# A change to a kernel

A Trainium2 kernel in raw Bass. Each change is traced through the code before it is run; then its result is given, and at the end why.

## The inputs

From the reference program:

~~~python
D_MODEL = 1024
BATCH = 1
SEQ = 512
DEPTH = 2
CTX_LEN = 256
GRID_W = 64
EPS = 1e-6
FOURIER_GROUPS = 4
FOURIER_GD = 64
FOURIER_W = FOURIER_GROUPS * FOURIER_GD
ATT_HEADS = 8
ATT_KV_HEADS = 2
ATT_GROUP = ATT_HEADS // ATT_KV_HEADS
HEAD_DIM = 64
ATT_W = ATT_HEADS * HEAD_DIM
ATT_KV_W = ATT_KV_HEADS * HEAD_DIM
HG_HEADS = 4
HG_DK = 64
HG_DV = 64
HG_W = HG_HEADS * HG_DK
MIX_W = FOURIER_W + ATT_W + HG_W
OFF_FOURIER = 0
OFF_Q = OFF_FOURIER + FOURIER_W
OFF_K = OFF_Q + ATT_W
OFF_V = OFF_K + ATT_KV_W
OFF_FF = OFF_V + ATT_KV_W
OFF_FB = OFF_FF + HG_W
OFF_I = OFF_FB + HG_W
OFF_HQ = OFF_I + HG_W
OFF_G = OFF_HQ + HG_W
PROJ_W = OFF_G + HG_W
D_FF = -(-8 * D_MODEL // (3 * 256)) * 256
ROPE_THETA = 10000.0
Q_BLOCK = 128
HG_CHUNK = 64
N_EVEN = (DEPTH + 1) // 2
N_ODD = DEPTH // 2
D_FF_2 = 2816
NORM_EPS = 1e-6
ATTN_HEADS = 8
ATTN_WIDTH = ATTN_HEADS * HEAD_DIM
ROT_DIM = HEAD_DIM // 4
ROPE_THETA_2 = 500000.0
MOBA_BLOCK = 256
MOBA_TOPK = 3
MOBA_Q_CHUNK = 32
def setup_inputs(seed=0):
    out = dict(first_inputs(seed))
    for name, value in second_inputs(seed + 1).items():
        if name != "x":
            out[name + "_2"] = value
    return out
def setup_inputs(seed=0):
    import zlib
    import numpy as np
    out = dict(_drawn_inputs(seed))
    spreads = {}
    factors = {'q_norm': 8.0,
     'k_norm': 8.0,
     'hg_norm': 4.688,
     'lru_gate_a_b_2': 39.458,
     'lru_gate_x_b_2': 8.0}
    for name, (base, spread) in spreads.items():
        noise = np.random.default_rng([zlib.crc32(name.encode()), seed]).standard_normal(out[name].shape)
        drawn = base * np.exp(spread * noise) if base else spread * noise
        out[name] = __import__('jax').numpy.asarray(drawn.astype(out[name].dtype))
    for name, factor in factors.items():
        out[name] = (out[name] * factor).astype(out[name].dtype)
    return out
~~~

## The kernel

This version passes the check below. Parts that the changes do not touch are left out, as marked.

~~~python
from contextlib import ExitStack
import numpy as np
import concourse.bass as bass
from concourse import mybir
F32 = mybir.dt.float32
F32R = mybir.dt.float32r
U8 = mybir.dt.uint8
ALU = mybir.AluOpType
ACT = mybir.ActivationFunctionType
AX_X = mybir.AxisListType.X
P = 128
D = 1024
NC = D // P
SEQ, CTX = 512, 256
TOK = SEQ + CTX
BANK = 512
DEPTH = 2
HD = 64
DFF = 2816
GROUPS = [8, 8, 6]
PANEL = NC * 2 * P
EPS = 1e-6
MOD = 6 * NC
SH_A, SC_A, G_A, SH_F, SC_F, G_F = (NC * j for j in range(6))
UF, UQ, UK, UV, UFF, UFB, UI, UHQ, UG, UN = 0, 2, 6, 7, 8, 10, 12, 14, 16, 18
LEVELS = 7
SCALE = HD ** -0.5
NEG = -1e30
# ... lines 29 to 38 left out
COL, NCOL = column_map()
class Ticket:
    def __init__(self, sem, c, k=0, i=None):
        self.sem, self.c, self.k, self.i = sem, c, k, i
    def value(self):
        return self.i * self.k + self.c if self.k else self.c
    def at(self, step):
        return Ticket(self.sem, self.c + self.k * step)
class Carry:
    def __init__(self, book):
        self.t, self.stamp = [], None
        book.carries.append(self)
        self.book = book
    def set(self, *t):
        self.t, self.stamp = list(t), self.book.loop
    def add(self, *t):
        if self.stamp is not self.book.loop:
            self.t = []
        self.t, self.stamp = self.t + list(t), self.book.loop
# ... lines 58 to 71 stand in the diff
        final = {c: list(c.t) for c in self.carries if c.stamp is loop}
        for c, t, stamp in before:
# ... lines 74 to 86 stand in the diff
            for e in self.engines:
                e.flush()
        self.loop = None
        for c in self.carries:
            if c.stamp is loop:
# ... lines 92 to 107 stand in the diff
            elif inc:
                ins.then_inc(self.sem, 1)
        if sem is not None or not inc:
            return None
        self.n += 1
# ... lines 113 to 119 stand in the diff
        for t in tickets:
            if t is None:
                continue
            seen = self.near.get(t.sem) if t.k else self.known.get(t.sem)
            if t.k and (seen is None or seen[0] is not self.book.loop or seen[1] < t.c) or \
                    not t.k and (seen is None or seen < t.c):
                self.pending.append(t)
                if t.k:
                    self.near[t.sem] = (self.book.loop, t.c)
                else:
                    self.known[t.sem] = t.c
    def flush(self, fence=False):
        for t in self.pending:
            self.e.wait_ge(t.sem, t.value())
        if fence and any(t.k for t in self.pending):
            self.e.nop(nofuse=True)
        self.pending = []
    def take(self, carry):
        loop = self.book.loop
        if loop is None or carry.stamp is loop:
            self.wait(*carry.t)
        elif self.book.dry:
            loop["guards"].append((self, carry))
        elif carry in loop["final"]:
            self.wait(*[Ticket(t.sem, t.c - loop["per"][t.sem], loop["per"][t.sem], loop["i"])
                        if t.sem in loop["per"] else t for t in loop["final"][carry]])
        else:
# ... lines 147 to 157 stand in the diff
            return scope.enter_context(nc.sbuf_tensor(name, shape, dt))
        def semaphore(name):
            return stack.enter_context(nc.semaphore(name))
        book = Book(nc)
# ... lines 162 to 173 stand in the diff
        WL = [sb(f"WL{s}", [P, NC, 2 * P], F32R) for s in range(2)]
        C = sb("C", [P, NCOL])
# ... lines 176 to 186 stand in the diff
        def load(eng, *pairs):
            sem = semaphore(f"load_{loads[0]}")
            loads[0] += 1
            eng.flush()
            for dst, src in pairs:
                eng.e.dma_start(dst, src).then_inc(sem, 16)
            return Ticket(sem, 16 * len(pairs))
        def col(name, j=0, n=1):
            return C[:, ds(COL[name] + j, n)]
        def everyone(*engines):
            return [Ticket(e.sem, e.n) for e in (engines or (T, A, V, G))]
        for s in range(2):
            SP.dma_start(raw[:, s, :], panels[s]).then_inc(raw_in[s], 16)
        with nc.sync.Fori(1, n_panels // 2) as i:
            for s in range(2):
                SP.wait_ge(low_done, i * 2 + (s - 1))
# ... lines 203 to 208 stand in the diff
        def split(offset=0):
            n = split_n[0] + offset
            loop = book.loop
            k, i = (1, loop["i"]) if loop else (0, None)
            s = n % 2
            A.wait(Ticket(raw_in[s], 16 * (n // 2 + 1), 16 * k, i))
            A.take(used[s])
            A.do(ac.activation, WH[s].rearrange("p k n -> p (k n)"), raw[:, s, :], ACT.Copy, sem=high_done)
# ... lines 217 to 223 stand in the diff
            k2, i = (2, loop["i"]) if loop else (0, None)
            if not last:
# ... lines 226 to 231 stand in the diff
                    T.take(bank[2 + j])
                for k in range(nk):
                    T.wait(*ready(k))
# ... lines 235 to 243 left out
                    bank[2 + j].set(t)
# ... lines 245 to 251 stand in the diff
                    panel(u, nk, rhs, ready, ctx, epilogue, first + u, False)
# ... lines 253 to 260 stand in the diff
                panel(0, nk, rhs, ready, ctx, epilogue, first + 2 * pairs + u, final and u == left - 1)
# ... lines 262 to 290 stand in the diff
            return t
        def normed(XH, XL, ctx, gain, shift, free):
# ... lines 293 to 316 left out
        def split_chunks(XH, XL, src, n, ctx, src_ready, free):
            tickets = []
# ... lines 319 to 325 stand in the diff
                t = A.do(ac.activation, XH[:, c, 0:N], src(c)[:, 0:N], ACT.Copy)
                V.wait(t)
# ... lines 328 to 371 stand in the diff
                XL = sb(f"XL_{tag}", [P, NC, N], F32R, scope)
# ... lines 373 to 385 stand in the diff
                            A.wait(t)
# ... lines 387 to 401 left out
                        V.wait(ta)
# ... lines 403 to 405 left out
                        hid.set(tv)
# ... lines 407 to 431 stand in the diff
                for a, b, q in spans(ctx):
                    t = V.do(ve.scalar_tensor_tensor, X[:, ds(c, 1), a:b], PS[:, ds(2 * q + j, 1), 0:b - a],
# ... lines 434 to 439 stand in the diff
            A.wait(*src_t)
# ... lines 441 to 454 left out
        def rope(dst, src, N, tab, direct, rotate, t_src, t_dst):
# ... lines 456 to 477 left out
            V.wait(t2)
# ... lines 479 to 486 left out
        def attend(scope, tag, dest, n_chunks, prep, tiles, K, Vt, v_half, groups, t_kv, t_mask,
# ... lines 488 to 491 left out
            OT = [sb(f"OT{s}_{tag}", [P, P], F32, scope) for s in range(2)]
# ... lines 493 to 499 stand in the diff
            for grp in range(groups):
                kv_of = (lambda c: grp) if groups > 1 else (lambda c: c)
                def body(i, grp=grp):
# ... lines 503 to 537 left out
                    def turn(x, t_exp):
# ... lines 539 to 559 left out
                        V.take(c_PT[b])
# ... lines 561 to 566 stand in the diff
                        b, nkt = x % 2, nk // P
                        done, t_inv = turned
                        T.wait(*done)
# ... lines 570 to 580 left out
                        t = V.do(ve.tensor_scalar, OT[ob][:, h * HD:(h + 1) * HD], PS[:, 6, v0:v0 + HD], rinv[b][:],
# ... lines 582 to 605 stand in the diff
            A.wait(*t_dst)
            for j in range(n):
# ... lines 608 to 611 left out
                t = A.do(ac.activation, dst(j), PS[:, b, 0:P], ACT.Copy)
# ... lines 613 to 619 stand in the diff
                Z = sb(f"Z_{l}", [P, 2, SEQ], F32, scope)
                FX = sb(f"FX_{l}", [P, 2, SEQ // P, SEQ], F32, scope)
                FC = sb(f"FC_{l}", [P, 2, CTX // P, CTX], F32, scope)
                G.wait(*t_in)
                t_tab = load(G, (WF[:], w_four[l]), (FX[:], dft_x), (FC[:], dft_c))
                T.wait(*t_in)
                A.wait(*t_in)
                V.wait(*t_in)
                T.wait(t_tab)
                t_ab = None
                for tt in range((TOK if ctx else SEQ) // P):
                    b = 4 + tt % 2
                    T.take(bank[b])
# ... lines 633 to 637 left out
                    t_ab = A.do(ac.activation, AB[:, tt].rearrange("p a b n -> p (a b n)"), PS[:, b, :], ACT.Copy)
                    bank[b].set(t_ab)
                for a, n, tab in ((0, SEQ, FX), (SEQ, CTX, FC))[:2 if ctx else 1]:
                    nt = n // P
                    T.wait(t_ab)
                    for fc in range(2):
                        T.take(bank[fc])
                        for x in range(2 * nt):
                            t = T.do(te.matmul, PS[:, fc, 0:n], AB[:, a // P + x // 2, fc, x % 2, :],
# ... lines 647 to 659 left out
# ... lines 660 to 666 stand in the diff
                kr = sb(f"kr_{l}", [P, TOK], F32, scope)
# ... lines 668 to 672 left out
                T.wait(t_tab)
                V.wait(t_tab)
# ... lines 675 to 683 left out
                N = TOK if ctx else SEQ
# ... lines 685 to 697 left out
# ... lines 698 to 704 stand in the diff
# ... lines 705 to 764 left out
                N = TOK if ctx else SEQ
# ... lines 766 to 916 left out
                def next_state(d, w):
# ... lines 918 to 934 left out
# ... lines 935 to 948 stand in the diff
                    t = head_norm(O[:, fc, 0:N], O[:, fc, 0:N], N, col("hg_norm", l), c_O.t)
# ... lines 950 to 970 stand in the diff
            outs = semaphore("out_landed")
            A.wait(*wait)
            A.flush()
            ac.dma_start(out, X[:, :, 0:SEQ]).then_inc(outs, 16)
            ac.wait_ge(outs, 16)
        with ExitStack() as first:
            cv = sb("cv", [P, NC, 2], F32, first)
            t = load(A, (cv[:], cvec))
            A.wait(t)
            t_cv = A.do(ac.activation, cv[:], cv[:], ACT.Silu)
# ... lines 981 to 995 stand in the diff
                    U = sb(f"U_{l}", [P, UN, TOK], F32, mixing)
                    with ExitStack() as scope:
                        XH = sb(f"XHp_{l}", [P, NC, TOK], F32R, scope)
# ... lines 999 to 1007 stand in the diff
                                ta = A.do(ac.activation, U[:, ds(c, 1), 0:SEQ], PS[:, j:j + 1, 0:SEQ], ACT.Copy)
                                bank[j].set(ta)
                                if ctx:
                                    V.wait(t)
                                    tv = V.do(ve.tensor_copy, U[:, ds(c, 1), SEQ:TOK], PS[:, 2 + j:3 + j, 0:CTX])
# ... lines 1013 to 1019 stand in the diff
                            gemm((UN - UHQ) // 2, NC, (XH, XL), ready, False, project(False), first=UHQ // 2)
# ... lines 1021 to 1023 left out
                    with ExitStack() as scope:
                        N = TOK if full else SEQ
# ... lines 1026 to 1074 stand in the diff
            with ExitStack() as scope:
                Y = sb(f"Y_{tag}", [P, NC, SEQ], F32, scope)
                c_Y = Carry(book)
                c_Y.set(*everyone())
                def down(c, grp, j, t):
# ... lines 1080 to 1084 left out
# ... lines 1085 to 1095 stand in the diff
                KR = sb("KR2", [P, SEQ], F32, scope)
# ... lines 1097 to 1101 left out
                V.wait(t_tab)
# ... lines 1103 to 1111 left out
                attend(scope, "m", lambda c, q0: U[:, ds(c, 1), q0:q0 + P], 4, prep, tiles,
                       lambda kv, h, k0, n: KZ[h][:, k0:k0 + n],
# ... lines 1114 to 1120 stand in the diff
                r_, i_, u_, a_ = ([sb(f"lru_{n}{s}", [P, SEQ], F32, scope) for s in range(2)] for n in "riua")
# ... lines 1122 to 1139 left out
                for c in range(4):
# ... lines 1141 to 1175 left out
                    V.wait(t, t2)
# ... lines 1177 to 1180 left out
                    t = V.do(ve.tensor_tensor, U[:, 4 + c, :], r_[s][:], U[:, 16 + c, :], ALU.mult)
# ... lines 1182 to 1188 stand in the diff
# ... lines 1189 to 1202 left out
                    c_y[s].set(t)
# ... lines 1204 to 1212 stand in the diff
                with ExitStack() as scope:
# ... lines 1214 to 1221 stand in the diff
                    t = attention2(U, everyone())
# ... lines 1223 to 1225 left out
                with ExitStack() as scope:
# ... lines 1227 to 1241 stand in the diff
    for h in range(heads):
        base = (source if source is not None else h) * HD
        for first, w in pairs:
# ... lines 1245 to 1293 left out
    causal = np.where(np.arange(P)[None, :] <= np.arange(P)[:, None], 0, NEG).astype(f)
    return dict(mats=mats, rope1=rope1, rope2=rope2, dft_x=dft(SEQ), dft_c=dft(CTX), masks=masks, causal=causal,
                head_mask=np.repeat(np.eye(2, dtype=f), HD, 0))
# ... lines 1297 to 1307 left out
    both = np.concatenate([gate.reshape(D, DFF // P, P), up.reshape(D, DFF // P, P)], 2).reshape(D, 2 * DFF)
    both = column_panels(both)
    out, at = [], 0
    for nk in GROUPS:
# ... lines 1312 to 1335 left out
    panels = np.concatenate(parts, 0)
    assert len(panels) % 2 == 0, len(panels)
    ada = np.concatenate([column_panels(a["w_ada"][l]) for l in range(DEPTH)], 0)
# ... lines 1339 to 1344 left out
    return dict(xT=xT, cvec=cvec, cols=np.ascontiguousarray(cols), panels=panels, ada_panels=ada, w_four=w_four,
                lru_gates=gates, **tables())
# ... lines 1347 to 1354 left out
    program(nc, out=out, **args)
# ... lines 1356 to 1358 left out
~~~

## The check

Each version is built for the chip and then run in the instruction-level simulator with its race detector on. The run must end, and the outputs must be finite and agree with the reference within bounds. A version can fail by a data race, a semaphore race, a deadlock, NaN or inf, wrong values, a read of memory that it has not written, or a refusal by the build. The simulator fills memory that was never written with NaN and refuses most reads of bytes that still belong to an earlier tile. The race detector takes semaphore waits and drains, with what follows from them, as order. Queue order serves between TensorE's matmuls and transposes, except in the row-tile case below; on another engine it does not order a compute instruction's write after an earlier compute instruction's read, whatever the distance. It also counts as data races, when nothing orders them, two engines on one PSUM bank and 32-partition quadrant, reads included; two matmuls from different row tiles of one tiling mode into one bank and quadrant; and two Pool instructions in which different Q7 cores both read or both write the same 16 partitions, the cores being counted from each operand's start partition. A wait on an engine's compute instruction covers its earlier compute instructions. Most reads of SBUF or PSUM bytes last written under another tensor's name are refused, padding included.

## Change 1, to the kernel above

~~~diff
--- before.py
+++ after.py
@@ -58,14 +58,18 @@
 class Book:
     def __init__(self, nc):
         self.nc, self.engines, self.carries, self.loop, self.dry = nc, [], [], None, False
-    def repeat(self, steps, body):
+    def repeat(self, steps, body, peel=False):
         if steps == 1:
             body(0)
             return
+        first = 0
+        if peel:
+            body(0)
+            first = 1
         before = [(c, list(c.t), c.stamp) for c in self.carries]
         base = {e: e.n for e in self.engines}
         known = {e: dict(e.known) for e in self.engines}
-        self.loop, self.dry = {"guards": [], "final": {}, "per": {}, "i": None}, True
+        self.loop, self.dry = {"guards": [], "final": {}, "per": {}, "i": None, "first": first}, True
         loop = self.loop
         body(0)
         per = {e.sem: e.n - base[e] for e in self.engines}
@@ -74,13 +78,15 @@
             c.t, c.stamp = t, stamp
         for e in self.engines:
             e.n, e.known = base[e], known[e]
+        for c, t in final.items():
+            final[c] = [Ticket(x.sem, x.c - per[x.sem] * first) if x.sem in per else x for x in t]
         self.loop, self.dry = None, False
         for engine, carry in loop["guards"]:
             if carry in final:
                 engine.wait(*carry.t)
         for e in self.engines:
             e.flush()
-        with self.nc.Fori(0, steps) as i:
+        with self.nc.Fori(first, steps) as i:
             loop.update(per=per, final=final, i=i)
             self.loop = loop
             body(i)
@@ -92,16 +98,17 @@
                 c.t, c.stamp = [t.at(steps - 1) for t in c.t], None
         for e in self.engines:
             assert e.n == base[e] + per[e.sem]
-            e.n = base[e] + steps * per[e.sem]
+            e.n = base[e] + (steps - first) * per[e.sem]
             e.near = {}
 class Engine:
-    def __init__(self, book, engine, sem):
+    def __init__(self, book, engine, sem, gpsimd=False):
         self.book, self.e, self.sem, self.n, self.known, self.near = book, engine, sem, 0, {}, {}
-        self.pending = []
+        self.pending, self.gpsimd = [], gpsimd
         book.engines.append(self)
     def do(self, op, *args, inc=True, sem=None, **kw):
         if not self.book.dry:
-            self.flush(op.__name__ in ("activation", "copy_predicated"))
+            self.flush(op.__name__ in ("activation", "copy_predicated") or
+                       self.gpsimd and op.__name__ in ("tensor_scalar", "scalar_tensor_tensor"))
             ins = op(*args, **kw)
             if sem is not None:
                 ins.then_inc(sem, 1)
@@ -113,7 +120,8 @@
         loop = self.book.loop
         if loop is None:
             return Ticket(self.sem, self.n)
-        return Ticket(self.sem, self.n, loop["per"].get(self.sem, 0), loop["i"])
+        per = loop["per"].get(self.sem, 0)
+        return Ticket(self.sem, self.n - per * loop["first"], per, loop["i"])
     def wait(self, *tickets):
         if self.book.dry:
             return
@@ -147,11 +155,9 @@
             self.wait(*carry.t)
 def ds(start, n):
     return slice(start, start + n) if isinstance(start, int) else bass.ds(start, n)
-MARKS = []
 def program(nc, xT, cvec, cols, panels, ada_panels, w_four, lru_gates, mats, rope1, rope2, dft_x, dft_c, masks,
-            causal, head_mask, out, dbg=None, stop=None):
-    n_panels = panels.shape[0] if stop is None else \
-        dict(mix0=14, ffn0=48, mix1=62, ffn1=96, b00=130, b01=144, b02=178, b10=212, b11=228)[stop]
+            causal, head_mask, out):
+    n_panels = panels.shape[0]
     stack = ExitStack()
     with stack:
         def sb(name, shape, dt=F32, scope=stack):
@@ -162,12 +168,12 @@
         T = Engine(book, nc.tensor, semaphore("tensor_done"))
         A = Engine(book, nc.scalar, semaphore("scalar_done"))
         V = Engine(book, nc.vector, semaphore("vector_done"))
-        G = Engine(book, nc.gpsimd, semaphore("gpsimd_done"))
+        G = Engine(book, nc.gpsimd, semaphore("gpsimd_done"), True)
         SP = nc.sync
         te, ac, ve, gp = nc.tensor, nc.scalar, nc.vector, nc.gpsimd
         raw_in = [semaphore(f"panel_landed_{s}") for s in range(2)]
         high_done, low_done = semaphore("panel_high"), semaphore("panel_low")
-        ada_in = [semaphore(f"ada_landed_{s}") for s in range(2)]
+        ada_in = [semaphore(f"ada_landed_{s}") for s in range(8)]
         X = sb("X", [P, NC, TOK])
         raw = sb("raw", [P, 2, PANEL])
         WH = [sb(f"WH{s}", [P, NC, 2 * P], F32R) for s in range(2)]
@@ -176,11 +182,14 @@
         M = sb("M", [P, mats.shape[1], P])
         mod = sb("mod", [P, DEPTH, MOD, 2])
         SQ = [sb(f"SQ{s}", [P, TOK]) for s in range(2)]
+        SS = sb("SS", [P, TOK])
         RS = sb("RS", [P, TOK])
+        eps = sb("eps", [P, 1])
+        one = sb("one", [P, 1])
         HM = sb("HM", [P, 2])
         PS = stack.enter_context(nc.psum_tensor("PS", [P, 8, BANK], F32))
         bank = [Carry(book) for _ in range(8)]
-        c_SQ, c_RS, c_X, c_XN = [Carry(book), Carry(book)], Carry(book), Carry(book), Carry(book)
+        c_SQ, c_RS, c_SS, c_X = [Carry(book), Carry(book)], Carry(book), Carry(book), Carry(book)
         ONES, EYE, BO, RQ, D0, D1, R0, R1, R2, DC, DS = (M[:, j, :] for j in range(11))
         stack.enter_context(nc.Block())
         loads = [0]
@@ -203,6 +212,8 @@
                 SP.dma_start(raw[:, s, :], panels[bass.ds(i * 2 + s, 1)].rearrange("a p n -> p (a n)"))\
                     .then_inc(raw_in[s], 16)
         t_const = load(G, (C[:], cols), (M[:], mats), (HM[:], head_mask))
+        t_eps = V.do(ve.memset, eps[:], EPS)
+        t_one = V.do(ve.memset, one[:], 1.0)
         t_cv_x = load(A, (X[:, :, :], xT))
         split_n = [0]
         used = [Carry(book), Carry(book)]
@@ -217,7 +228,7 @@
             V.wait(Ticket(high_done, n + 1, 2 * k, i))
             V.do(ve.tensor_tensor, WL[s].rearrange("p k n -> p (k n)"), raw[:, s, :],
                  WH[s].bitcast(F32).rearrange("p k n -> p (k n)"), ALU.subtract, sem=low_done)
-        def panel(n_local, nk, rhs, ready, ctx, epilogue, p, last):
+        def panel(n_local, nk, rhs, ready, ctx, epilogue, p, last, beside=None):
             n = split_n[0] + n_local
             s = n % 2
             loop = book.loop
@@ -226,6 +237,8 @@
                 split(n_local + 1)
             XH, XL = rhs
             for j in range(2):
+                if beside:
+                    beside(j)
                 T.wait(Ticket(low_done, n + 1, k2, i))
                 T.take(bank[j])
                 if ctx:
@@ -245,7 +258,7 @@
                 if j == 1:
                     used[s].set(t)
                 epilogue(p * 2 + j, j, t)
-        def gemm(n, nk, rhs, ready, ctx, epilogue, final=False, first=0):
+        def gemm(n, nk, rhs, ready, ctx, epilogue, final=False, first=0, beside=None):
             pairs = n // 2 - (1 if final else 0)
             if pairs == 1:
                 for u in range(2):
@@ -253,8 +266,11 @@
             elif pairs > 1:
                 def body(i):
                     for u in range(2):
-                        panel(u, nk, rhs, ready, ctx, epilogue, i * 2 + (first + u), False)
-                book.repeat(pairs, body)
+                        panel(u, nk, rhs, ready, ctx, epilogue, i * 2 + (first + u), False,
+                              (lambda j: beside(i, 2 * u + j)) if beside else None)
+                    if beside:
+                        beside(i, 4)
+                book.repeat(pairs, body, pairs > 2)
             split_n[0] += 2 * pairs
             left = n - 2 * pairs
             for u in range(left):
@@ -262,29 +278,41 @@
                 split_n[0] += 1
         def spans(ctx):
             return [(0, SEQ, 0), (SEQ, TOK, 1)] if ctx else [(0, SEQ, 0)]
-        def mean_square(src, n, ctx):
+        def squares_begin(ctx):
+            V.take(c_SS)
+            c_SS.set(V.do(ve.memset, SS[:, 0:TOK if ctx else SEQ], 0.0))
+        def squares(src, u, ctx, *ready):
             N = TOK if ctx else SEQ
+            A.wait(*ready)
+            A.take(c_SQ[u])
+            t = A.do(ac.activation, SQ[u][:, 0:N].unsqueeze(1), src, ACT.Square)
+            V.wait(t)
+            V.take(c_SS)
+            t2 = V.do(ve.tensor_tensor, SS[:, 0:N], SS[:, 0:N], SQ[u][:, 0:N], ALU.add)
+            c_SQ[u].set(t2)
+            c_SS.set(t2)
+            return t
+        def squares_end(ctx):
+            T.take(c_SS)
             T.take(bank[6])
             T.take(bank[7])
+            for a, b, q in spans(ctx):
+                t = T.do(te.matmul, PS[:, 6 + q, 0:b - a], ONES, SS[:, a:b], start=True, stop=True)
+            c_SS.set(t)
+            inverse_root(6, TOK if ctx else SEQ, t)
+        def mean_square(src, n, ctx):
+            squares_begin(ctx)
+            N = TOK if ctx else SEQ
             for c in range(n):
-                u = c % 2
-                A.take(c_SQ[u])
-                A.take(c_X)
-                t = A.do(ac.activation, SQ[u][:, 0:N], src(c)[:, 0:N], ACT.Square)
-                T.wait(t)
-                for a, b, q in spans(ctx):
-                    t = T.do(te.matmul, PS[:, 6 + q, 0:b - a], ONES, SQ[u][:, a:b], start=c == 0, stop=c == n - 1)
-                c_SQ[u].set(t)
-            inverse_root(6, N, t)
+                squares(src(c)[:, 0:N].unsqueeze(1), c % 2, ctx)
+            squares_end(ctx)
         def inverse_root(b, N, t):
-            V.wait(t)
-            V.take(c_RS)
+            A.wait(t, t_eps)
+            A.take(c_RS)
             flat = PS[:, b:b + 2, :].rearrange("p b n -> p (b n)")
-            t = V.do(ve.tensor_scalar, RS[:, 0:N], flat[:, 0:N], EPS, None, ALU.add)
+            t = A.do(ac.activation, RS[:, 0:N], flat[:, 0:N], ACT.Sqrt, bias=eps[:])
             bank[b].set(t)
             bank[b + 1].set(t)
-            A.wait(t)
-            t = A.do(ac.activation, RS[:, 0:N], RS[:, 0:N], ACT.Sqrt)
             V.wait(t)
             t = V.do(ve.reciprocal, RS[:, 0:N], RS[:, 0:N])
             c_RS.set(t)
@@ -319,7 +347,6 @@
             N = TOK if ctx else SEQ
             A.wait(*free)
             V.wait(*free)
-            mark("split_w_out")
             A.wait(*src_ready)
             V.wait(*src_ready)
             for c in range(n):
@@ -328,44 +355,77 @@
                 tickets.append(V.do(ve.tensor_tensor, XL[:, c, 0:N], src(c)[:, 0:N],
                                     XH[:, c, 0:N].bitcast(F32), ALU.subtract))
             return lambda k: [tickets[k]]
-        def modulation(l, cv, t_cv):
-            scope = ExitStack()
-            ada_raw = sb(f"ada_raw_{l}", [P, 2, NC, 2 * P], F32, scope)
-            A.wait(*everyone())
-            def body(i):
-                for s in range(2):
-                    loop = book.loop
-                    k, it = (16, loop["i"]) if loop else (0, None)
-                    A.take(c_ada[s])
-                    if not book.dry:
-                        A.flush()
-                        ac.dma_start(ada_raw[:, s, :, :].rearrange("p k n -> p (k n)"),
-                                     ada_panels[bass.ds(i * 2 + (l * MOD // 2 + s), 1)]
-                                     .rearrange("a p n -> p (a n)")).then_inc(ada_in[s], 16)
-                    T.wait(Ticket(ada_in[s], 16 * (l * MOD // 4 + 1), k, it))
-                    T.wait(t_cv)
-                    T.take(bank[4 + s])
-                    for j in range(2):
-                        for k_ in range(NC):
-                            t = T.do(te.matmul, PS[:, 4 + s, j * 2:j * 2 + 2], ada_raw[:, s, k_, j * P:(j + 1) * P],
-                                     cv[:, k_, :], start=k_ == 0, stop=k_ == NC - 1, inc=k_ == NC - 1 and j == 1)
-                    c_ada[s].set(t)
-                    V.wait(t)
-                    V.wait(t_const)
-                    bias = C[:, ds(i * 4 + (COL["b_ada"] + l * MOD + 2 * s), 2)].unsqueeze(2).broadcast_to([P, 2, 2])
-                    t = V.do(ve.tensor_tensor, mod[:, l, ds(i * 4 + 2 * s, 2), :],
-                             PS[:, 4 + s, 0:4].rearrange("p (a b) -> p a b", a=2), bias, ALU.add)
-                    bank[4 + s].set(t)
-            book.repeat(MOD // 4, body)
-            t = Ticket(V.sem, V.n)
-            V.wait(t)
-            for sc in (SC_A, SC_F):
-                t = V.do(ve.tensor_scalar, mod[:, l, sc:sc + NC, :], mod[:, l, sc:sc + NC, :], 1.0, None, ALU.add)
+        def modulation_buffers(tag, n, scope):
+            ring = sb(f"ada_{tag}", [P, n, NC, 2 * P], F32, scope)
+            AD[:] = [sb(f"AD{s}_{tag}", [P, 2, 2 * P], F32, scope) for s in range(2)]
+            for s in range(2):
+                c_ada[s].set(*everyone())
+                c_AD[s].set(*everyone())
+            return ring
+        def modulation_fetch(ring, slot, n):
+            G.take(c_ada[slot])
+            if not book.dry:
+                G.flush()
+                gp.dma_start(ring[:, slot].rearrange("p k n -> p (k n)"),
+                             ada_panels[ds(n, 1)].rearrange("a p n -> p (a n)")).then_inc(ada_in[slot], 16)
+        def modulation_terms(ring, slot, landed):
+            s = slot % 2
+            done = []
+            for e, eng, q in ((V, ve, 0), (G, gp, 1)):
+                e.wait(landed, t_cv)
+                e.take(c_AD[s])
+                t = e.do(eng.tensor_scalar, AD[s][:, q, :], ring[:, slot, 0, :], cv[:, 0, q:q + 1], None, ALU.mult)
+                for k in range(1, NC):
+                    e.wait(t)
+                    t = e.do(eng.scalar_tensor_tensor, AD[s][:, q, :], ring[:, slot, k, :], cv[:, k, q:q + 1],
+                             AD[s][:, q, :], ALU.mult, ALU.add)
+                done.append(t)
+            c_ada[slot].set(*done)
+            c_AD[s].set(*done)
+            return done
+        def modulation_sum(slot, l, p, terms):
+            s = slot % 2
+            b = 4 + s
+            T.wait(*terms, t_one)
+            T.take(bank[b])
+            for j in range(2):
+                for q in range(2):
+                    t = T.do(te.matmul, PS[:, b, 2 * j + q:2 * j + q + 1], AD[s][:, q, j * P:(j + 1) * P], one[:],
+                             start=True, stop=True, inc=j == 1 and q == 1)
+            c_AD[s].set(t)
+            V.wait(t, t_const)
+            bias = C[:, ds(p * 2 + (COL["b_ada"] + l * MOD), 2)].unsqueeze(2).broadcast_to([P, 2, 2])
+            t = V.do(ve.tensor_tensor, mod[:, l, ds(p * 2, 2), :],
+                     PS[:, b, 0:4].rearrange("p (a b) -> p a b", a=2), bias, ALU.add)
+            bank[b].set(t)
+        def one_plus(l, sc):
+            t = V.do(ve.tensor_scalar, mod[:, l, sc:sc + NC, :], mod[:, l, sc:sc + NC, :], 1.0, None, ALU.add)
             A.wait(t)
             V.wait(t)
-            scope.close()
-        c_ada = [Carry(book), Carry(book)]
-        def ffn(tag, ctx, gain, shift, down, final=False):
+        def modulation_beside(ring, l, first, rounds, pairs):
+            n0 = ada_count[0]
+            ada_count[0] += rounds * pairs
+            plan = {1: ("F0 F1", "V0", "V1 S0", "", "S1"), 2: ("F0 F1", "V0 F2", "V1 S0 F3", "S1 V2 V3", "S2 S3")}
+            terms = {}
+            def beside(i, x):
+                loop = book.loop
+                for what in plan[rounds][x].split():
+                    m = int(what[1])
+                    p = i * (2 * rounds) + (first + m)
+                    if what[0] == "F":
+                        modulation_fetch(ring, m % 2, p + l * (MOD // 2))
+                    elif what[0] == "V":
+                        k, it = (16 * rounds, loop["i"]) if loop else (0, None)
+                        landed = 16 * (n0 + m // 2 + 1 + (0 if loop else i * rounds))
+                        terms[m] = modulation_terms(ring, m % 2, Ticket(ada_in[m % 2], landed, k, it))
+                    else:
+                        modulation_sum(m % 2, l, p, terms[m])
+            return beside
+        c_ada = [Carry(book) for _ in range(8)]
+        c_AD = [Carry(book) for _ in range(2)]
+        AD = []
+        ada_count = [0]
+        def ffn(tag, ctx, gain, shift, down, begin, final=False, ada=None):
             N = TOK if ctx else SEQ
             with ExitStack() as scope:
                 XH = sb(f"XH_{tag}", [P, NC, N], F32R, scope)
@@ -373,13 +433,11 @@
                 HH = sb(f"HH_{tag}", [P, NC, N], F32R, scope)
                 HL = sb(f"HL_{tag}", [P, NC, N], F32R, scope)
                 GA = [sb(f"GA{s}_{tag}", [P, N], F32, scope) for s in range(1)]
-                mark("ffn " + tag)
-                mean_square(lambda c: X[:, c, :], NC, ctx)
-                mark(" normed")
+                squares_end(ctx)
+                begin()
                 ready = normed(XH, XL, ctx, gain, shift, everyone())
                 c_GA, c_hid = Carry(book), Carry(book)
                 for g, nk in enumerate(GROUPS):
-                    mark(" gu")
                     hid = Carry(book)
                     def gate_up(c, j, t, hid=hid):
                         if j == 0:
@@ -407,25 +465,27 @@
                     def c_of(c):
                         return half[0]
                     half = [0]
-                    panel_epilogue(nk, (XH, XL), ready, ctx, gate_up, half)
+                    panel_epilogue(nk, (XH, XL), ready, ctx, gate_up, half, ada(scope, g) if ada else None)
                     t_hid = hid.t
                     def ready_h(k, nk=nk, t_hid=t_hid):
                         return t_hid if k == nk - 1 else [Ticket(V.sem, t_hid[0].c - per_chunk(ctx))]
-                    mark(" down")
                     gemm(NC // 2, nk, (HH, HL), ready_h, ctx, lambda c, j, t, g=g: down(c, g, j, t),
                          final=final and g == len(GROUPS) - 1)
                 return everyone()
         def per_chunk(ctx):
             return 3 if ctx else 2
-        def panel_epilogue(nk, rhs, ready, ctx, gate_up, half):
+        def panel_epilogue(nk, rhs, ready, ctx, gate_up, half, beside):
             pairs = nk // 2
             def body(i):
                 for u in range(2):
                     half[0] = i * 2 + u
-                    panel(u, NC, rhs, ready, ctx, gate_up, 0, False)
-            book.repeat(pairs, body)
+                    panel(u, NC, rhs, ready, ctx, gate_up, 0, False,
+                          (lambda j: beside(i, 2 * u + j)) if beside else None)
+                if beside:
+                    beside(i, 4)
+            book.repeat(pairs, body, True)
             split_n[0] += nk
-        def add_to_x(l, g_col, ctx):
+        def add_to_x(l, g_col, ctx, sum_group, sum_ctx):
             def down(c, g, j, t):
                 V.wait(t)
                 V.take(c_X)
@@ -434,6 +494,8 @@
                              mod[:, l, ds(c + g_col, 1), q:q + 1].rearrange("p a b -> p (a b)"),
                              X[:, ds(c, 1), a:b], ALU.mult, ALU.add)
                     bank[2 * q + j].set(t)
+                if g == sum_group:
+                    t = squares(X[:, ds(c, 1), 0:TOK if sum_ctx else SEQ], j, sum_ctx, t)
                 c_X.set(t)
             return down
         def head_norm(dst, src, N, gain, src_t):
@@ -493,7 +555,7 @@
             nmax = [sb(f"nmax{s}_{tag}", [P, 1], F32, scope) for s in range(2)]
             rsum = [sb(f"rsum{s}_{tag}", [P, 1], F32, scope) for s in range(2)]
             rinv = [sb(f"rinv{s}_{tag}", [P, 1], F32, scope) for s in range(2)]
-            c_QR, c_U = Carry(book), Carry(book)
+            c_QR = Carry(book)
             c_PB, c_PT, c_OT = ([Carry(book), Carry(book)] for _ in range(3))
             c_nm, c_rs = ([Carry(book), Carry(book)] for _ in range(2))
             steps = [(q0, k0, nk, dm, h) for q0, k0, nk, dm in tiles for h in range(2)]
@@ -561,6 +623,7 @@
                         done.append(V.do(ve.tensor_copy, PT[b][:, half:nk], PS[:, 5, 0:nk - half]))
                         bank[5].set(done[-1])
                         V.wait(t_exp)
+                        V.take(c_rs[b])
                         return done, V.do(ve.reciprocal, rinv[b][:], rsum[b][:])
                     def values(x, turned):
                         q0, k0, nk, dm, h = steps[x]
@@ -582,24 +645,26 @@
                                  None, ALU.mult)
                         c_rs[b].set(t)
                         bank[6].set(t)
-                        if h == 1:
-                            T.wait(t)
-                            T.take(bank[7])
-                            t = T.do(te.transpose, PS[:, 7, 0:P], OT[ob][:, :], EYE)
-                            c_OT[ob].set(t)
-                            A.wait(t)
-                            t = A.do(ac.activation, dest(c, q0), PS[:, 7, 0:P].unsqueeze(1), ACT.Copy)
-                            bank[7].set(t)
-                            c_U.set(t)
+                        return (ob, q0, t) if h == 1 else None
+                    def turn_back(ob, q0, t):
+                        T.wait(t)
+                        T.take(bank[7])
+                        t = T.do(te.transpose, PS[:, 7, 0:P], OT[ob][:, :], EYE)
+                        c_OT[ob].set(t)
+                        A.wait(t)
+                        t = A.do(ac.activation, dest(c, q0), PS[:, 7, 0:P].unsqueeze(1), ACT.Copy)
+                        bank[7].set(t)
                     n = len(steps)
-                    exps, turns = {}, {}
+                    exps, turns, back = {}, {}, None
                     for x in range(-2, n):
                         if x + 2 < n:
                             exps[x + 2] = scores(x + 2)
                         if 0 <= x + 1 < n:
                             turns[x + 1] = turn(x + 1, exps[x + 1])
-                        if x >= 0:
-                            values(x, turns[x])
+                        if back:
+                            turn_back(*back)
+                        back = values(x, turns[x]) if x >= 0 else None
+                    turn_back(*back)
                 book.repeat(n_chunks // groups, body)
         def token_major(dst, src, n, t_src, t_dst):
             T.wait(*t_src)
@@ -613,7 +678,6 @@
                 bank[b].set(t)
             return t
         def fourier(l, U, ctx, t_in):
-            mark("AB")
             with ExitStack() as scope:
                 AB = sb(f"AB_{l}", [P, TOK // P, 2, 2, P], F32, scope)
                 WF = sb(f"WF_{l}", [P, 2, 2 * P], F32, scope)
@@ -660,7 +724,6 @@
                     V.wait(t)
             return everyone()
         def attention1(l, U, ctx, t_in):
-            mark("rope_")
             with ExitStack() as scope:
                 tab = sb(f"rope_{l}", [P, 2, TOK], F32, scope)
                 KK = [[sb(f"KK{kv}{h}_{l}", [P, TOK], F32, scope) for h in range(2)] for kv in range(2)]
@@ -698,7 +761,6 @@
             return everyone()
         def hgrn(l, U, ctx, t_in):
             NT = TOK // P
-            mark("cum")
             with ExitStack() as scope:
                 cum = sb(f"cum_{l}", [P, 2, 2, TOK], F32, scope)
                 E = [sb(f"E{d}_{l}", [P, LEVELS + 2, 2, P], F32, scope) for d in range(2)]
@@ -935,14 +997,12 @@
                     c_el[d].set(t)
                     bank[4 + d].set(t)
                 nx, nctx = SEQ // P, CTX // P
-                mark("hg steps")
                 def ctx_body(i):
                     pair((i + nx, i * -1 + (NT - 1)), ctx)
                 def x_body(i):
                     pair((i, i * -1 + (nx - 1)), True)
                 book.repeat(nctx, ctx_body)
                 book.repeat(nx, x_body)
-                mark("hg read")
                 A.wait(*c_O.t)
                 for fc in range(2):
                     t_g = A.do(ac.activation, U[:, UG + fc, 0:N], U[:, UG + fc, 0:N], ACT.Silu)
@@ -950,21 +1010,6 @@
                     V.wait(t, t_g)
                     V.do(ve.tensor_tensor, U[:, 6 + fc, 0:N], O[:, fc, 0:N], U[:, UG + fc, 0:N], ALU.mult)
             return everyone()
-        def mark(name):
-            if dbg is not None:
-                import re
-                m = re.search(r"(\d+)", str(nc.get_next_instruction_name()))
-                MARKS.append((int(m[1]), name))
-        def checkpoint(name):
-            if dbg is not None and name in dbg:
-                sem = semaphore("dbg_" + name)
-                t = everyone()
-                G.wait(*t)
-                G.flush()
-                gp.dma_start(dbg[name], X[:, :, :]).then_inc(sem, 16)
-                for e in (T, A, V, G):
-                    e.wait(Ticket(sem, 16))
-            return stop == name
         def finish(wait):
             for e in (T, V, G):
                 e.flush()
@@ -981,15 +1026,33 @@
             A.wait(t_cv_x, t_const)
             V.wait(t_cv_x, t_const)
             T.wait(t_const)
-            mean_square(lambda c: X[:, c, :], NC, True)
-            mark("mod0")
-            modulation(0, cv, t_cv)
+            with ExitStack() as scope:
+                ring = modulation_buffers("start", 8, scope)
+                for s in range(8):
+                    modulation_fetch(ring, s, s)
+                mean_square(lambda c: X[:, c, :], NC, True)
+                terms = {}
+                for s in range(9):
+                    if s < 8:
+                        terms[s] = modulation_terms(ring, s, Ticket(ada_in[s], 16))
+                    if s:
+                        modulation_sum(s - 1, 0, s - 1, terms[s - 1])
+                V.wait(Ticket(V.sem, V.n))
+                one_plus(0, SC_A)
+                ada_count[0] = 1
+            def ada_in_ffn(scope, g):
+                if g == 0:
+                    ada_ring.append(modulation_buffers("ffn", 2, scope))
+                    return modulation_beside(ada_ring[0], 1, 0, 2, 4)
+                return modulation_beside(ada_ring[0], 1, 16, 1, 4) if g == 1 else None
+            ada_ring = []
             split(0)
             for l in range(DEPTH):
                 full = l < DEPTH - 1
                 if l:
-                    mark("mod1")
-                    modulation(l, cv, t_cv)
+                    V.wait(Ticket(V.sem, V.n))
+                    one_plus(l, SC_A)
+                    one_plus(l, SC_F)
                 def gain_of(j, l=l):
                     return lambda c, q: mod[:, l, j + c, q:q + 1]
                 with ExitStack() as mixing:
@@ -999,9 +1062,8 @@
                         XL = sb(f"XLp_{l}", [P, NC, TOK], F32R, scope)
                         free = everyone()
                         if l:
-                            mean_square(lambda c: X[:, c, :], NC, True)
+                            squares_end(True)
                         ready = normed(XH, XL, True, gain_of(SC_A), gain_of(SH_A), free)
-                        mark("win")
                         def project(ctx):
                             def epilogue(c, j, t):
                                 A.wait(t)
@@ -1013,7 +1075,10 @@
                                     bank[2 + j].set(tv)
                             return epilogue
                         if full:
-                            gemm(UN // 2, NC, (XH, XL), ready, True, project(True))
+                            ring = modulation_buffers("win", 2, scope)
+                            gemm(UN // 2, NC, (XH, XL), ready, True, project(True),
+                                 beside=modulation_beside(ring, 0, 8, 2, 4))
+                            one_plus(0, SC_F)
                         else:
                             gemm(UK // 2, NC, (XH, XL), ready, False, project(False))
                             gemm((UHQ - UK) // 2, NC, (XH, XL), ready, True, project(True), first=UK // 2)
@@ -1026,49 +1091,63 @@
                         XH = sb(f"XHo_{l}", [P, NC, N], F32R, scope)
                         XL = sb(f"XLo_{l}", [P, NC, N], F32R, scope)
                         ready = split_chunks(XH, XL, lambda c: U[:, c, :], NC, full, t, t)
-                        add = add_to_x(l, G_A, full)
+                        add = add_to_x(l, G_A, full, 0, full)
+                        squares_begin(full)
                         gemm(NC // 2, NC, (XH, XL), ready, full, lambda c, j, t: add(c, 0, j, t))
-                if checkpoint(f"mix{l}"):
-                    finish(everyone())
-                    return
-                ffn(f"f{l}", full, gain_of(SC_F), gain_of(SH_F), add_to_x(l, G_F, full))
-                if checkpoint(f"ffn{l}"):
-                    finish(everyone())
-                    return
-            mean_square(lambda c: X[:, c, :], NC, False)
+                ffn(f"f{l}", full, gain_of(SC_F), gain_of(SH_F),
+                    add_to_x(l, G_F, full, len(GROUPS) - 1, full), lambda full=full: squares_begin(full),
+                    ada=ada_in_ffn if l == 0 else None)
+            squares_end(False)
+            squares_begin(False)
             V.take(c_RS)
             V.take(c_X)
             for c in range(NC):
                 t = V.do(ve.scalar_tensor_tensor, X[:, c, 0:SEQ], X[:, c, 0:SEQ], col("final", c), RS[:, 0:SEQ],
                          ALU.mult, ALU.mult)
+                t_sq = squares(X[:, c:c + 1, 0:SEQ], c % 2, False, t)
             c_RS.add(t)
-            c_X.set(t)
-        def post_norm(src, g, half, ready):
-            mark("post")
+            c_X.set(t, t_sq)
+        YS = [sb(f"YS{s}", [P, SEQ]) for s in range(2)]
+        c_YS = [Carry(book), Carry(book)]
+        for y in c_YS:
+            y.set(*everyone())
+        def post_norm(src, g, half, ready, more):
             A.wait(*ready)
             V.wait(*ready)
-            mean_square(src, NC, False)
-            V.take(c_RS)
+            squares_end(False)
+            if more:
+                squares_begin(False)
             t = V.do(ve.tensor_scalar, col("post", g * NC, NC), col("post", g * NC, NC), 0.5 if half else 1.0, None,
                      ALU.mult)
             V.wait(t)
             V.take(c_X)
+            V.take(c_RS)
+            t_sq = None
+            t = scaled(0, src, g)
             for c in range(NC):
-                u = c % 2
-                V.take(c_SQ[u])
-                t = V.do(ve.scalar_tensor_tensor, SQ[u][:, 0:SEQ], src(c)[:, 0:SEQ], col("post", g * NC + c),
-                         RS[:, 0:SEQ], ALU.mult, ALU.mult)
+                t_next = scaled(c + 1, src, g) if c + 1 < NC else None
                 V.wait(t)
-                t = V.do(ve.tensor_tensor, X[:, c, 0:SEQ], X[:, c, 0:SEQ], SQ[u][:, 0:SEQ], ALU.add)
-                c_SQ[u].set(t)
-            c_RS.add(t)
-            c_X.set(t)
+                t = V.do(ve.tensor_tensor, X[:, c, 0:SEQ], X[:, c, 0:SEQ], YS[c % 2][:], ALU.add)
+                c_YS[c % 2].set(t)
+                if more:
+                    t_sq = squares(X[:, c:c + 1, 0:SEQ], c % 2, False, t)
+                t_x, t = t, t_next
+            c_RS.add(t_x)
+            c_X.set(t_x, t_sq)
+            out_ready.append(t_x)
+        def scaled(c, src, g):
+            V.take(c_YS[c % 2])
+            return V.do(ve.scalar_tensor_tensor, YS[c % 2][:], src(c)[:, 0:SEQ], col("post", g * NC + c),
+                        RS[:, 0:SEQ], ALU.mult, ALU.mult)
+        out_ready = []
         def pre_gain(g):
             return lambda c, q: col("pre", g * NC + c)
-        def store(dst, evict=True):
+        def store(dst, summed=False):
             def epilogue(c, j, t):
                 A.wait(t)
                 ta = A.do(ac.activation, dst(c), PS[:, j:j + 1, :], ACT.Copy)
+                if summed:
+                    ta = squares(PS[:, j:j + 1, :], j, False, t)
                 bank[j].set(ta)
             return epilogue
         def ffn2(tag, g, final=False):
@@ -1085,11 +1164,12 @@
                     else:
                         t = V.do(ve.tensor_tensor, y, PS[:, j:j + 1, :], y, ALU.add)
                     bank[j].set(t)
+                    if grp == len(GROUPS) - 1:
+                        squares(y, j, False, t)
                     c_Y.set(t)
-                ffn(tag, False, pre_gain(g), None, down, final)
-                post_norm(lambda c: Y[:, c, :], g, True, c_Y.t)
+                ffn(tag, False, pre_gain(g), None, down, lambda: squares_begin(False), final)
+                post_norm(lambda c: Y[:, c, :], g, True, c_Y.t, not final)
         def attention2(U, t_in):
-            mark("rope2_t")
             with ExitStack() as scope:
                 tab = sb("rope2_t", [P, 2, SEQ], F32, scope)
                 cm = sb("cm", [P, P], F32, scope)
@@ -1114,7 +1194,6 @@
                        lambda c, kt: VT[:, kt, ds(c * P, P)], lambda kv, h: h, 1, [t_v], t_tab, cm[:])
             return everyone()
         def lru(U, t_in):
-            mark("WG")
             with ExitStack() as scope:
                 WG = sb("WG", [P, 2, 4, P], F32, scope)
                 xc = [sb(f"xc{s}", [P, SEQ], F32, scope) for s in range(2)]
@@ -1182,7 +1261,6 @@
                     c_u[s].set(t)
             return everyone()
         def short_conv(U, t_in):
-            mark("y =")
             with ExitStack() as scope:
                 y = [sb(f"y{s}", [P, SEQ], F32, scope) for s in range(2)]
                 c_y = [Carry(book), Carry(book)]
@@ -1204,9 +1282,6 @@
             return everyone()
         for l in range(DEPTH):
             ffn2(f"a{l}", 3 * l)
-            if checkpoint(f"b{l}0"):
-                finish(everyone())
-                return
             n_in = (20, 24)[l]
             with ExitStack() as mixing:
                 U = sb(f"U2_{l}", [P, n_in, SEQ], F32, mixing)
@@ -1214,8 +1289,7 @@
                     XH = sb(f"XHq_{l}", [P, NC, SEQ], F32R, scope)
                     XL = sb(f"XLq_{l}", [P, NC, SEQ], F32R, scope)
                     free = everyone()
-                    mark("win")
-                    mean_square(lambda c: X[:, c, :], NC, False)
+                    squares_end(False)
                     ready = normed(XH, XL, False, pre_gain(3 * l + 1), None, free)
                     gemm(n_in // 2, NC, (XH, XL), ready, False, store(lambda c: U[:, ds(c, 1), :]))
                 if l == 0:
@@ -1227,15 +1301,10 @@
                     XH = sb(f"XHr_{l}", [P, NC, SEQ], F32R, scope)
                     XL = sb(f"XLr_{l}", [P, NC, SEQ], F32R, scope)
                     ready = split_chunks(XH, XL, lambda c: U[:, c, :], NC, False, t, t)
-                    gemm(NC // 2, NC, (XH, XL), ready, False, store(lambda c: U[:, ds(c + 8, 1), :]))
-                    post_norm(lambda c: U[:, 8 + c, :], 3 * l + 1, False, everyone())
-            if checkpoint(f"b{l}1"):
-                finish(everyone())
-                return
+                    squares_begin(False)
+                    gemm(NC // 2, NC, (XH, XL), ready, False, store(lambda c: U[:, ds(c + 8, 1), :], True))
+                    post_norm(lambda c: U[:, 8 + c, :], 3 * l + 1, False, everyone(), True)
             ffn2(f"b{l}", 3 * l + 2, final=l == DEPTH - 1)
-            if checkpoint(f"b{l}2"):
-                finish(everyone())
-                return
         finish(everyone())
 def rotation(pairs, heads=2, source=None):
     m = np.zeros((P, P), np.float32)
~~~

### Trace

1. Hunks in order.
- `Book.repeat`: optional peeled first trip, `first`, ticket normalisation, `Fori(first, steps)`.
- `Engine`: `gpsimd` flag and a fence before Pool `tensor_scalar`/`scalar_tensor_tensor`.
- Names: `ada_in` grows to 8 semaphores; new `SS`, `eps`, `one`, `c_SS`; memsets on V.
- `panel`/`gemm`/`panel_epilogue`: a `beside` callback.
- Sums of squares: `squares_begin`, `squares`, `squares_end` accumulate in `SS`, one matmul per span into banks 6/7. `inverse_root` reads PSUM on A with `bias=eps`.
- Modulation: Pool DMAs into a ring, V and G products into `AD`, matmuls against `one` in banks 4/5.
- `add_to_x`, `store`, `down` add squares; `attend` delays the transpose back; `post_norm` uses `YS`.
- `mark`, `checkpoint` and `dbg` go.

2. Peel arithmetic. The peeled body runs with `loop` None, then `base` is taken. Tickets inside are `self.n - per * loop["first"]` with `k = per`. For i=1 the value is `per + n - per`, the true count. `final` is normalised the same way, so `t.c - loop["per"]` plus `per*i` at i=1 names the peeled trip's ticket. `t.at(steps - 1)` gives the last trip. `e.n = base + (steps - first) * per` agrees with three looped trips of four.

3. Panel counters under the peel. `split_n` is not moved by the peeled trip. `Ticket(low_done, n + 1, k2, i)` with k2=2 gives n+3 at i=1 and n+7 at i=3. `raw_in` gives 16*(n//2+1)+16 at i=1. Both match two panels per trip.

4. `ada_in` values. Start: one DMA per slot, 16 each, `ada_count` = 1. Win: n0=1, rounds 2. Peel: m=0 waits 32, m=2 waits 48. At i=1 `k=32` gives 64 and 80; at i=3, 128 and 144 (nine DMAs per slot). `ada_count` becomes 9; FFN group 0 starts at 160, ends at 17 DMAs; group 1 starts at 288. Can a later DMA fill an earlier wait? A refetch does `G.take(c_ada[slot])`, which holds both consumers' last tickets, and each consumer waited for the landing. No two fetches share a semaphore in flight.

5. Coverage. Start does p=0..7, columns 0..15, `SH_A` and `SC_A`. Win: 9 panels, 4 pairs, p=8..23. FFN: p=0..15, then `i*2 + 16 + m`, 16..23. All 24 panels of each layer are written once.

6. `AD` and banks 4/5. Plan 2: S0 precedes V2 and S1 precedes V3, so `e.take(c_AD[s])` sees T's ticket before rewriting. V writes q=0, G writes q=1; T waits both through `terms`. Four `start=True` matmuls use disjoint columns; the Trainium skill (PSUM) says such a start clears bits, not data, and nothing accumulates afterwards. V's bias add waits T; the next use of the bank takes V's ticket. Pool operands are all SBUF and start at partition 0; every chained step has `e.wait(t)`.

7. `one_plus(0, SC_F)` has no self-wait in front of it. Does V read its own writes unordered? `SC_F` is columns 32..39, p=16..19, written in trip i=2. In trip i=3 V's product chain waits on V tickets later than those sums, so they are covered. Layer 1 has an explicit `V.wait(Ticket(V.sem, V.n))`. `SC_A` at the start has it too.

8. `ready_h` uses `t_hid[0].c - per_chunk(ctx)`. Extra V instructions now sit between chunks. The last chunk issues three V instructions, so c-3 is at or after chunk nk-2's ticket; the wait only becomes later.

9. Squares. In `add_to_x`, V writes X, A waits `t`, squares, and `c_X.set(t)` holds A's ticket, so V's next X write follows the read. `SQ` goes through `c_SQ`; `SS` through `c_SS`, including T's read before the next memset. Each `squares_end` has a preceding begin: mean_square; mix0 to f0; f0 to l=1; mix1 to f1; f1 to final; the final norm to the first `ffn2`; each `ffn2`'s own begin, and the one before each output `gemm` of the last loop, to the `post_norm` that follows; and every `post_norm` with `more` to the next `squares_end`. In `store`, `ta` is the Square's ticket, which covers the Copy before `bank[j]` is released.

10. `inverse_root` now writes `RS` on A. `A.take(c_RS)` takes V's readers, which `c_RS.add` records in printed places; `normed` and `head_norm` are left out. `t_eps` is waited.

11. `post_norm`. `scaled(c+1)` takes `c_YS[(c+1)%2]`, the add of c-1. The add waits its own `t`. After the shift `t_x` is the last add; a None `t_sq` is skipped by `wait`. `YS` may reuse freed bytes, but its carries hold `everyone()` and it is written before being read.

12. `attend`. `turn_back` is called before the next `values`, so `c_OT[ob]` is set before `OT` is reused; the last is emitted after the loop. `V.take(c_rs[b])` guards `rinv`.

13. Space in the win scope, bytes per partition: X 24576, raw 16384, WH 16384, WL 16384, M at least 5632, mod 768, SQ 6144, SS 3072, RS 3072, small ones about 80: 92496. U 55296 gives 147792; XHp and XLp 49152 give 196944; ring 16384 gives 213328; AD 4096 gives 217424, plus C. The FFN: 92496 + 98304 + 3072 + 20480 = 214352 plus C. The Trainium skill (SBUF) gives 224 KiB = 229376 active and about 208 KiB = 212992 with the descriptor scratch reserved. Both totals fit the first figure and exceed the second. Lines 1347 to 1354, ahead of `program(nc, ...)`, are left out, and no printed line shows how much scratch this build reserves. This stays open and is the largest risk.

14. Deadlock. Every wait of T, A, V and G names a ticket issued earlier in one sequential order, SP's loop waits only for the split two panels back, and the fetch flushes G's waits before its DMA. Nothing circular appears.

15. Weighing. Orders, counts and coverage close. A space refusal would come first if the full 16 KiB scratch is held back; the fence written for Pool pointer-scalar instructions inside just these loops points to a layout meant to be built. The riskiest new access is the ring refetch, closed by `G.take(c_ada[slot])`. The forecast is a narrow pass, with a build refusal for space as the alternative.

Verdict before the run: it passes the check (chance of passing: 60 in 100).

### Result

The version was refused by the build.

~~~text
ValueError: I-170: Engine Pool is invalid for TensorScalarPtr instruction. Must be DVE. A scalar_tensor_tensor runs only on the Vector engine (DVE), and the compiler refuses the program. Use nc.vector.scalar_tensor_tensor
  line 1424, in kernel: program(nc, out=out, **args)
  line 1037, in program: terms[s] = modulation_terms(ring, s, Ticket(ada_in[s], 16))
  line 380, in modulation_terms: t = e.do(eng.scalar_tensor_tensor, AD[s][:, q, :], ring[:, slot, k, :], cv[:, k, q:q + 1],
  line 112, in do: ins = op(*args, **kw)
~~~

## Trying a fix

The message refuses `scalar_tensor_tensor` on Pool: only the Vector engine has it. `modulation_terms` loops over `((V, ve, 0), (G, gp, 1))`. V's chain is built first, then Pool's `tensor_scalar` for k = 0 passes, and at k = 1 `eng` is `gp` in the `eng.scalar_tensor_tensor` line that change 1 added. The start call with s = 0 meets it first; the win and FFN calls share the line. No other printed Pool call uses this op. A repair that keeps the split over V and Pool can give Pool a multiply and an add, an intermediate buffer, and order for that buffer. Moving q = 1 to V would drop the split over two engines. `SQ[s]` already exists, is idle beside these panels and has the carry `c_SQ[s]`, so it needs no added space.

~~~diff
--- before.py
+++ after.py
@@ -375,12 +375,21 @@
                 e.wait(landed, t_cv)
                 e.take(c_AD[s])
+                if e is G:
+                    e.take(c_SQ[s])
                 t = e.do(eng.tensor_scalar, AD[s][:, q, :], ring[:, slot, 0, :], cv[:, 0, q:q + 1], None, ALU.mult)
                 for k in range(1, NC):
                     e.wait(t)
-                    t = e.do(eng.scalar_tensor_tensor, AD[s][:, q, :], ring[:, slot, k, :], cv[:, k, q:q + 1],
-                             AD[s][:, q, :], ALU.mult, ALU.add)
+                    if e is G:
+                        t = e.do(eng.tensor_scalar, SQ[s][:, 0:2 * P], ring[:, slot, k, :], cv[:, k, q:q + 1],
+                                 None, ALU.mult)
+                        e.wait(t)
+                        t = e.do(eng.tensor_tensor, AD[s][:, q, :], AD[s][:, q, :], SQ[s][:, 0:2 * P], ALU.add)
+                    else:
+                        t = e.do(eng.scalar_tensor_tensor, AD[s][:, q, :], ring[:, slot, k, :], cv[:, k, q:q + 1],
+                                 AD[s][:, q, :], ALU.mult, ALU.add)
                 done.append(t)
             c_ada[slot].set(*done)
             c_AD[s].set(*done)
+            c_SQ[s].set(done[1])
             return done
         def modulation_sum(slot, l, p, terms):
~~~

Pool now issues only `tensor_scalar` and `tensor_tensor`, each behind a wait on the one before, so both the product and the reuse of `SQ[s]` are ordered. `c_SQ[s]` orders the next square, and Pool's count per chain rises from 8 to 15, which `per` measures by itself. No space is added, but the totals of step 13 stay unsettled and the refusal hid every later allocation. A pass is somewhat likelier than a second refusal. Chance of passing: 66 in 100.

The patched version passed the check.

The run confirms that the build accepts Pool's multiply and add pair, that the order through `c_SQ` holds, and that the space left open in step 13 fits; the patched version was not run on a chip. The patch cures the fault and keeps both engines. It writes each fused step meant for Pool as two instructions and ties `SQ[s]` to each Pool chain. That `SQ[s]` is idle beside the panels rests partly on left-out lines such as `normed`.

## Why change 1 failed

The rule that decides is the builder's: a `scalar_tensor_tensor` runs only on the Vector engine. It comes from the message. Operand memory, shapes and waits play no part.

Before the change, `modulation` multiplied `ada_raw` by `cv` with matmuls on TensorE and added the bias on V, so Pool had no arithmetic there.

On a chip. The build refuses this version, so no program exists and nothing reaches a chip.

The trace in hindsight. Step 6 left the gap. It closed the Pool half with "Pool operands are all SBUF and start at partition 0; every chained step has `e.wait(t)`". That sentence is true, and it checks memory and order, but closing there assumes that Pool may issue the instruction at all. The printed pair `(G, gp, 1)` beside `eng.scalar_tensor_tensor` shows the opcode going to Pool, and a check of each opcode against its engine would have met it.

Step 15 took the Pool fence as a sign of "a layout meant to be built". A flag naming an instruction proves nothing about its legality, so that inference was unsound. The forecast of a pass in the same step was false, and the refusal it named as the alternative, for space, was not the one that came.

Step 13 named space as the largest risk. It is not the fault: the build stopped in the start block, before the win and FFN buffers were made. The patched version allocates the same buffers and passes, so the space does fit in this build. It also runs the peel and the new `post_norm` order unchanged, which the failing build never reached, and the squares, of which the failing build had reached only those of the first `mean_square`.

To carry over. When a change moves work to Pool, by name or through an engine variable, list each opcode that Pool would be given and check that Pool may issue it, besides looking at operands and waits; `scalar_tensor_tensor` is Vector only, by the builder's message.
